# A change to a kernel

A Trainium2 kernel in raw Bass. Each change is traced through the code before it is run; then its result is given, and at the end why.

## The inputs

From the reference program:

~~~python
D_MODEL = 1024
BATCH = 1
SEQ = 1024
DEPTH = 1
DEC_BATCH = 1
DEC_SEQ = 512
PAST_LEN = 128
N_HEADS_M = 4
DH_M = 256
W_M = N_HEADS_M * DH_M
CHUNK = 64
N_HEADS_A = 16
N_KV_A = 4
GROUP_A = N_HEADS_A // N_KV_A
DH_A = 64
W_A = N_HEADS_A * DH_A
Q_BLOCK = 128
GRID_W = 64
AXIS_DIM = DH_A // 2
ROPE_THETA = 10000.0
EPS = 1e-6
SPLIT_SIZES = (W_M, W_M, W_M, W_M, W_M, 4 * N_HEADS_M,
               W_A, N_KV_A * DH_A, N_KV_A * DH_A, W_A, D_MODEL, D_MODEL)
N_IN_COLS = sum(SPLIT_SIZES)
kernel_name = "hybrid_mlstm_gqa_axial_encoder"
_drawn_inputs = setup_inputs
def setup_inputs(seed: int = 0) -> dict:
    key = jax.random.key(seed)
    ks = jax.random.split(key, 14)
    nrm = jax.random.normal
    x_prompt = nrm(ks[0], (BATCH, SEQ, D_MODEL), jnp.float32)
    x_sample = nrm(ks[1], (DEC_BATCH, DEC_SEQ, D_MODEL), jnp.float32)
    w_in = nrm(ks[2], (DEPTH, D_MODEL, N_IN_COLS), jnp.float32) * D_MODEL ** -0.5
    ib = 0.1 * nrm(ks[3], (DEPTH, 2, 1, N_HEADS_M), jnp.float32)
    fb = jnp.linspace(3.0, 6.0, N_HEADS_M, dtype=jnp.float32) + 0.1 * nrm(ks[4], (DEPTH, 2, 1, N_HEADS_M), jnp.float32)
    b_if = jnp.concatenate([ib, fb], axis=2)
    norm_pre = 1.0 + 0.05 * nrm(ks[5], (DEPTH, D_MODEL), jnp.float32)
    q_gain = 1.0 + 0.05 * nrm(ks[6], (DEPTH, DH_A), jnp.float32)
    k_gain = 1.0 + 0.05 * nrm(ks[7], (DEPTH, DH_A), jnp.float32)
    w_mo = nrm(ks[8], (DEPTH, W_M, D_MODEL), jnp.float32) * W_M ** -0.5
    w_ao = nrm(ks[9], (DEPTH, W_A, D_MODEL), jnp.float32) * W_A ** -0.5
    w_out = nrm(ks[10], (DEPTH, D_MODEL, D_MODEL), jnp.float32) * D_MODEL ** -0.5
    norm_final = 1.0 + 0.05 * nrm(ks[11], (D_MODEL,), jnp.float32)
    return {"x_prompt": x_prompt, "x_sample": x_sample, "w_in": w_in, "b_if": b_if,
            "norm_pre": norm_pre, "q_gain": q_gain, "k_gain": k_gain, "w_mo": w_mo,
            "w_ao": w_ao, "w_out": w_out, "norm_final": norm_final}
def setup_inputs(seed=0):
    import zlib
    import numpy as np
    out = dict(_drawn_inputs(seed))
    spreads = {}
    factors = {'q_gain': 8.0, 'k_gain': 8.0, 'w_ao': 2.946}
    for name, (base, spread) in spreads.items():
        noise = np.random.default_rng([zlib.crc32(name.encode()), seed]).standard_normal(out[name].shape)
        drawn = base * np.exp(spread * noise) if base else spread * noise
        out[name] = __import__('jax').numpy.asarray(drawn.astype(out[name].dtype))
    for name, factor in factors.items():
        out[name] = (out[name] * factor).astype(out[name].dtype)
    return out
~~~

## The kernel

This version passes the check below. Parts that the changes do not touch are left out, as marked.

~~~python
import concourse.bass as bass
from concourse import mybir
from contextlib import ExitStack
F32 = mybir.dt.float32
F32R = mybir.dt.float32r
ALU = mybir.AluOpType
ACT = mybir.ActivationFunctionType
AX = mybir.AxisListType
P = 128
D = 1024
SEQS = (1024, 512)
T = sum(SEQS)
TT = T // P
CH = 512
NCH = T // CH
KT = D // P
HM, DM = 4, 256
HA, KVA, DA = 16, 4, 64
GRP = HA // KVA
EPS = 1e-6
CREDIT = 1
W_M, W_A, W_KV = HM * DM, HA * DA, KVA * DA
# ... lines 23 to 28 left out
R_QM, R_OM, R_ZM, R_ZA, R_GM, R_END = 0, 2 * W_M, 3 * W_M, 4 * W_M, 4 * W_M + W_A, 4 * W_M + W_A + 2 * D
S_QA, S_KVA, S_VM, S_END = 0, W_A, W_A + 2 * W_KV, W_A + 2 * W_KV + W_M
UNIT = 512
CB = UNIT // P
NB = 6
NG = 12
QUADS = NG // 4
# ... lines 36 to 43 left out
    def sb(self, name, shape, dt=F32):
        return self.enter_context(self.nc.sbuf_tensor(f"{self.tag}_{name}", shape, dt))
    def pb(self, name, shape, dt=F32):
        return self.enter_context(self.nc.psum_tensor(f"{self.tag}_{name}", shape, dt))
    def sem(self, name):
        self.used.append(self.nc.alloc_semaphore(f"{self.tag}_{name}"))
        self.nc.gpsimd.sem_inc(self.used[-1], CREDIT)
        return self.used[-1]
    def sems(self, name, n):
        return [self.sem(f"{name}{i}") for i in range(n)]
# ... lines 54 to 60 left out
        self.act_hi = sc.sb("act_hi", [P, KT, T], F32R)
        self.act_lo = sc.sb("act_lo", [P, KT, T], F32R)
        self.w_hi = sc.sb("w_hi", [P, 2, KT, UNIT], F32R)
        self.w_lo = sc.sb("w_lo", [P, 2, KT, UNIT], F32R)
        self.raw = sc.sb("raw", [P, KT, UNIT])
        self.stage = sc.sb("stage", [P, QUADS, 4, CH])
        self.acc = [sc.pb(f"acc{b}", [P, CH]) for b in range(NB)]
        self.raw_loaded = sc.sem("raw_loaded")
        self.hi_split = sc.sems("hi_split", 2)
        self.lo_split = sc.sems("lo_split", 2)
        self.acc_full = sc.sems("acc_full", 2)
        self.evacuated = sc.sems("evacuated", NB)
        self.stored = sc.sems("stored", QUADS)
# ... lines 74 to 77 left out
        for _, late, kind, n in order:
# ... lines 79 to 87 left out
def load_unit(sp, g, w_cols, slot, pair, width=UNIT):
    sp.wait_ge(g.lo_split[1 - slot], CREDIT + KT * (pair + slot))
    sp.dma_start(g.raw[:, :, 0:width], w_cols).then_inc(g.raw_loaded, 16)
def split_hi_unit(nc, dve, g, slot, pair, width=UNIT):
# ... lines 92 to 95 left out
def split_lo_unit(nc, pool, g, slot, pair, width=UNIT):
# ... lines 97 to 100 left out
def product(nc, pe, out, stat_hi, stat_lo, mov_hi, mov_lo, before_k=None):
    for k in range(KT):
        if before_k:
            before_k(k)
        nc.tensor.matmul(out, stat_hi(k), mov_hi(k), start=(k == 0), stop=False)
        nc.tensor.matmul(out, stat_hi(k), mov_lo(k), start=False, stop=False)
        last = nc.tensor.matmul(out, stat_lo(k), mov_hi(k), start=False, stop=(k == KT - 1))
    return last
def multiply_unit(nc, pe, g, slot, pair, features, groups=NG, act_ready=None, before_group=None):
    for n in range(groups):
# ... lines 111 to 114 left out
        def before_k(k, n=n):
            if n == 0:
                pe.wait_ge(g.hi_split[slot], CREDIT + KT * pair + k + 1)
                pe.wait_ge(g.lo_split[slot], CREDIT + KT * pair + k + 1)
            if act_ready:
                act_ready(n, k)
        if features:
            c, cb = (n // CB, n % CB) if groups == NG else (n, 0)
# ... lines 123 to 130 left out
def drain_unit(nc, act, g, slot, pair, func, out_quad):
    unit = 2 * pair + slot
# ... lines 133 to 142 left out
def project(nc, x, w_in, norm_pre, p_feat, p_tok, gate_rows):
    with Scope(nc, "a") as sc:
        g = Gemm(sc)
        gain = sc.sb("gain", [P, D])
        ident = sc.sb("ident", [P, P])
        stat = sc.sb("stat", [P, 3, 4])
        flip = [sc.pb(f"flip{i}", [P, 4, P]) for i in range(2)]
        room = g.stage[:].rearrange("p a b c -> p (a b c)")
        xt = [room[:, j * D:(j + 1) * D] for j in range(3)]
        ht = [room[:, (3 + j) * D:(4 + j) * D] for j in range(3)]
        x_loaded = sc.sems("x_loaded", 3)
        gain_loaded = sc.sem("gain_loaded")
        ident_made = sc.sem("ident_made")
        squared = sc.sem("squared")
# ... lines 157 to 161 left out
        flipped_b = sc.sems("flipped_b", 3)
        act_hi_made = sc.sems("act_hi_made", 2)
        act_lo_made = sc.sems("act_lo_made", 2)
# ... lines 165 to 174 left out
        def over_pairs(eng, body):
            pair = 0
            for run in runs:
                if run[2] > 1:
                    with eng.Fori(0, run[2]) as i:
                        body(run, i + pair, i)
                else:
                    body(run, pair, 0)
                pair += run[2]
            return pair
        with nc.Block() as block:
            @block.sync
            def _(sp):
                sp.dma_start(gain[:], norm_pre.to_broadcast([P, D])).then_inc(gain_loaded, 16)
                for j in range(3):
                    sp.dma_start(xt[j], x[j * P:(j + 1) * P, :]).then_inc(x_loaded[j], 16)
                sp.dma_start(g.raw[:], w_cols[:, :, runs[0][1]:runs[0][1] + UNIT]).then_inc(g.raw_loaded, 16)
                with sp.Fori(1, TT // 3) as i:
                    for j in range(3):
                        sp.wait_ge(flipped_b[j], CREDIT + i)
                        sp.dma_start(xt[j], x[bass.ds(i * 3 * P + j * P, P), :]).then_inc(x_loaded[j], 16)
# ... lines 196 to 204 left out
            def _(pool):
                make_identity(nc, pool, ident, ident_made)
                pool.wait_ge(g.raw_loaded, CREDIT + 16)
                for k in range(KT):
                    nc.gpsimd.tensor_copy(g.w_hi[:, 0, k, :], g.raw[:, k, :]).then_inc(g.hi_split[0], 1)
# ... lines 210 to 248 left out
            def _(act):
# ... lines 250 to 267 left out
                def body(run, pair, i):
                    features, _, _, func, at = run
                    for slot in range(2):
                        if features:
                            rows = p_feat[bass.ds(i * 2 * UNIT + at + slot * UNIT, UNIT), :]
                            rows = rows.rearrange("(b p) t -> p b t", p=P)
# ... lines 274 to 322 left out
HALF = 32
def prepare_gates(nc, gate_rows, b_if, neg_max, floor, a_cols):
    with Scope(nc, "g") as sc:
        rows = 2 * HALF
# ... lines 327 to 332 left out
        a_out, m_out, f_out = (sc.sb(n, [rows, T]) for n in ("a_out", "m_out", "f_out"))
        cols = sc.sb("cols", [P, HM, NDIR, TT])
        ident = sc.sb("ident", [P, P])
        flip = [sc.pb(f"flip{i}", [P, TT // 2, rows]) for i in range(2)]
        ident_made, zeroed, loaded, chain, acts = (sc.sem(n) for n in
                                                   ("ident_made", "zeroed", "loaded", "chain", "acts"))
        a_final, m_final, f_final, flipped, cols_made, stored = (sc.sem(n) for n in (
            "a_final", "m_final", "f_final", "flipped", "cols_made", "stored"))
        fwd, bwd = slice(0, HALF), slice(HALF, rows)
        seqs, at = [], 0
        for n in SEQS:
            seqs.append(slice(at, at + n))
            at += n
        src = gate_rows.rearrange("(d g h) t -> d g h t", d=2, g=2)
        b_v = b_if.rearrange("l d g h -> (l d) g h")
        with nc.Block() as block:
            @block.sync
            def _(sp):
                sp.wait_ge(zeroed, CREDIT + 4)
                for d, r in ((0, 0), (1, HALF)):
                    sp.dma_start(i_raw[r:r + HM, :], src[d, 0]).then_inc(loaded, 16)
                    sp.dma_start(f_raw[r:r + HM, :], src[d, 1]).then_inc(loaded, 16)
                    sp.dma_start(i_bias[r:r + HM, :], b_v[d, 0].rearrange("(h o) -> h o", o=1)).then_inc(loaded, 16)
                    sp.dma_start(f_bias[r:r + HM, :], b_v[d, 1].rearrange("(h o) -> h o", o=1)).then_inc(loaded, 16)
                sp.wait_ge(m_final, CREDIT + 3)
                for d, r in ((0, HALF), (1, 0)):
                    sp.dma_start(neg_max[:, d, :], m_out[r:r + HM, :]).then_inc(stored, 16)
                sp.wait_ge(f_final, CREDIT + 3)
                for d, r in ((0, HALF), (1, 0)):
                    sp.dma_start(floor[:, d, :], f_out[r:r + HM, :]).then_inc(stored, 16)
                sp.wait_ge(cols_made, CREDIT + 4)
                sp.dma_start(a_cols.rearrange("h p d t -> p h d t"), cols[:]).then_inc(stored, 16)
                sp.wait_ge(stored, CREDIT + 16 * 5)
# ... lines 366 to 371 left out
            def _(dve):
                done = [0]
                def link(ins):
                    done[0] += 1
                    ins.then_inc(chain, 1)
# ... lines 377 to 431 left out
BLK = CH // P
# ... lines 433 to 437 left out
KQ_PIECES = [("k", 0), ("q", 0), ("k", 1), ("q", 1), ("k", 2), ("q", 2)]
# ... lines 439 to 462 left out
        for k, (engine, kind) in enumerate((("pe", "den"), ("act", "abs"), ("sp", "move"), ("dve", "invert"),
                                            ("sp", "keep"), ("sp", "spread"))):
# ... lines 465 to 482 left out
def mlstm(nc, p_feat, p_tok, neg_max, floor, a_cols, inverse, g_mem):
    with Scope(nc, "m") as sc:
# ... lines 485 to 500 left out
        w_hi = [sc.sb(f"w_hi{b}", [P, CH], F32R) for b in range(2)]
        w_lo = [sc.sb(f"w_lo{b}", [P, CH], F32R) for b in range(2)]
# ... lines 503 to 513 left out
        kq_loaded = sc.sems("kq_loaded", KQ_RING)
        v_loaded = sc.sem("v_loaded")
        nmax_loaded = sc.sems("nmax_loaded", NCH)
# ... lines 517 to 520 left out
        dec_made = sc.sems("dec_made", 2)
        weighed = sc.sems("weighed", 4)
# ... lines 523 to 525 left out
        floor_loaded = sc.sems("floor_loaded", NCH)
        max_made, inv_made, inv_stored = sc.sem("max_made"), sc.sem("inv_made"), sc.sem("inv_stored")
        norm_spread = sc.sems("norm_spread", NCH)
        scaled_part, scaled = sc.sem("scaled_part"), sc.sem("scaled")
        whi_made, wlo_made = sc.sems("whi_made", 2), sc.sems("wlo_made", 2)
        valued = sc.sems("valued", 2)
        out_read, out_made, out_stored = sc.sem("out_read"), sc.sem("out_made"), sc.sem("out_stored")
        wsum_count, n_w = {}, 0
        for n, (_, _, j, _) in enumerate(units):
            n_w += 1 if j is None else (3 if j < BLK - 1 else 2)
            wsum_count[n] = n_w
        WS = n_w
        def once_more(h):
            return not (isinstance(h, int) and h == 0)
        def piece(n, pc):
            return (slice(None), slice(None), slice(pc * CH, (pc + 1) * CH)) if n != "v" else \
                (slice(None), slice(pc * BLK, (pc + 1) * BLK), slice(None))
        def feat(row, h, c):
            v = p_feat[bass.ds(h * DM + row, DM), c * CH:(c + 1) * CH]
            return v.rearrange("(b p) t -> p b t", p=P)
        with nc.Block() as block:
            @block.sync
            def _(sp):
                def step(kind, c, h):
                    t = slice(c * CH, (c + 1) * CH)
                    if kind == "load kq":
                        m, (name, pc) = c, KQ_PIECES[c]
                        if m >= KQ_RING:
# ... lines 554 to 556 left out
                        sp.dma_start(raw_kq[m % KQ_RING][:], feat(R_QM + (W_M if name == "k" else 0), h, pc))\
# ... lines 558 to 607 left out
            def _(pool):
# ... lines 609 to 615 left out
                def step(kind, n, h):
                    if kind == "v low":
                        pool.wait_ge(v_hi, CREDIT + h * NCH + n + 1)
                        cut = piece("v", n)
# ... lines 620 to 646 left out
            def _(act):
                def step(kind, n, h):
                    if kind == "kq high":
                        name, pc = KQ_PIECES[n]
# ... lines 651 to 774 left out
            def _(pe):
                def kq_before(c, s):
                    return {0: 2 if s < BLK else 3, 1: 4, 2: 6}[c]
                def step(kind, n, h):
                    if kind == "scores":
# ... lines 780 to 783 left out
                        for d in range(2):
                            nc.tensor.matmul(scr[n % 4][:], hi["k"][:, d, src], hi["q"][:, d, t], start=(d == 0), stop=False)
                            nc.tensor.matmul(scr[n % 4][:], hi["k"][:, d, src], lo["q"][:, d, t], start=False, stop=False)
                            ins = nc.tensor.matmul(scr[n % 4][:], lo["k"][:, d, src], hi["q"][:, d, t], start=False, stop=(d == 1))
                        ins.then_inc(scored, 1)
                    elif kind == "den":
                        pe.wait_ge(wsum_step, CREDIT + h * WS + wsum_count[FIRST[n + 1] - 1])
                        pe.wait_ge(abs_made, CREDIT + h * NCH + n)
                        for d in range(NDIR):
                            ins = nc.tensor.matmul(den[:, d, :], ones[:], wsum[n][:, d, :], start=True, stop=True)
                        ins.then_inc(den_full, 1)
                    elif kind == "values":
# ... lines 796 to 802 left out
                        for d in range(2):
# ... lines 804 to 806 left out
                            ins = nc.tensor.matmul(hout[:, d, :], lo["v"][:, s, f], w_hi[par][:], start=False, stop=last)
# ... lines 808 to 810 left out
QK = HA + KVA
# ... lines 812 to 815 left out
        for engine, tick, kind in (
                ("sp", -0.7, "load"), ("dve", 0.0, "tables"), ("act", 0.0, "square"), ("dve", 0.15, "sum squares"),
                ("act", 0.3, "root"), ("dve", 0.35, "cosine"), ("dve", 0.4, "invert"), ("pool", 0.3, "sine"),
                ("dve", 0.75, "add"), ("pool", 0.85, "normalise"), ("act", 1.1, "high"), ("dve", 1.3, "low"),
                ("pe", 1.5, "transpose"), ("act", 1.6, "empty"), ("dve", 1.8, "empty"), ("sp", 2.0, "store")):
            plan[engine].append((tick + b, kind, b))
    return plan
def rotate(nc, p_tok, rope, q_gain, k_gain, stacks, v_stacks):
    with Scope(nc, "r") as sc:
# ... lines 825 to 828 left out
        stat = [sc.sb(f"stat{b}", [P, 3, QK]) for b in range(2)]
# ... lines 830 to 833 left out
        gain = sc.sb("gain", [P, 2, 2, DA])
# ... lines 835 to 838 left out
        loaded = sc.sems("loaded", 2)
        squared, summed, eps_added, rooted, rstd_made = (sc.sem(n) for n in (
            "squared", "summed", "eps_added", "rooted", "rstd_made"))
# ... lines 842 to 844 left out
        flipped = sc.sems("flipped", BANKS)
        emptied = sc.sems("emptied", BANKS)
        stored = sc.sems("stored", 2)
        halves = "p h (a b c) -> p h a b c"
        plan = rotation_plan()
        q_and_k = ((0, slice(0, HA)), (1, slice(HA, QK)))
        def at_start(i):
            return isinstance(i, int) and i == 0
        with nc.Block() as block:
            @block.sync
            def _(sp):
                for n, src in enumerate((q_gain, k_gain)):
                    sp.dma_start(gain[:, n, 0, :], src.to_broadcast([P, DA])).then_inc(gain_loaded, 16)
                def step(kind, b, i):
                    t, rows = i * 2 + b, bass.ds(i * (2 * P) + b * P, P)
                    if kind == "load":
                        if not at_start(i):
                            sp.wait_ge(stacked, CREDIT + 3 * t - 3)
                        sp.dma_start(x[b][:], p_tok[rows, S_QA:S_VM].rearrange("p (h d) -> p h d", d=DA))\
                            .then_inc(loaded[b], 16)
                        sp.dma_start(trig[b][:], rope[rows].rearrange("p (s d) -> p s d", d=DA)).then_inc(loaded[b], 16)
                    elif kind == "store":
                        sp.wait_ge(emptied[BY_ACT - 1], CREDIT + t + 1)
                        sp.wait_ge(emptied[BANKS - 1], CREDIT + t + 1)
                        sp.dma_start(stacks[:, :, rows].rearrange("n p t -> p n t"), flat[b][:]).then_inc(stored[b], 16)
                        sp.dma_start(v_stacks[rows], vst[b][:].rearrange("p h s d -> p h (s d)")).then_inc(stored[b], 16)
                over_turns(sp, plan["sp"], step, TT // 2, 2)
                for b in range(2):
                    sp.wait_ge(stored[b], CREDIT + 32 * (TT // 2))
            @block.gpsimd
            def _(pool):
# ... lines 876 to 882 left out
                def step(kind, b, i):
                    t = i * 2 + b
                    if kind == "sine":
                        pool.wait_ge(tab_made, CREDIT + 4 * t + 4)
                        pool.wait_ge(squared, CREDIT + t + 1)
# ... lines 888 to 999 left out
HEADS_IT = 4
UIT = NU * HEADS_IT
NCI = HEADS_IT * NCH
FLIPS = 3
QUARTERS = 4
def keys_of(q_tile):
    at = 0
# ... lines 1007 to 1041 left out
    for slot in range(2):
# ... lines 1043 to 1048 left out
def attend(nc, p_feat, stacks, v_stacks, g_att):
    with Scope(nc, "t") as sc:
# ... lines 1051 to 1067 left out
        qk_loaded = sc.sems("qk_loaded", 2)
        vg_loaded = sc.sems("vg_loaded", 2)
        scored = sc.sem("scored")
        max_made = sc.sem("max_made")
        exp_made = sc.sems("exp_made", 2)
        inv_made = sc.sem("inv_made")
        normed = sc.sem("normed")
        flipped = sc.sems("flipped", 3)
        hi_made, lo_made = sc.sems("hi_made", FLIPS), sc.sems("lo_made", FLIPS)
        multiplied = sc.sem("multiplied")
        low_made = sc.sem("low_made")
        summed = sc.sem("summed")
        gated, stored = sc.sem("gated"), sc.sems("stored", 2)
        before, per_slot = [], [0, 0, 0]
        for m, u in enumerate(units):
            before.append(per_slot[m % 3])
            per_slot[m % 3] += len(u[4])
        per_bank = [len(range(b, groups, FLIPS)) for b in range(FLIPS)]
        def place(m, i):
            return (slice(None), slice(4 * i, 4 * i + 4), slice((m % 4) * P, (m % 4 + 1) * P))
        with nc.Block() as block:
            @block.sync
            def _(sp):
                def step(kind, n, g):
                    first = isinstance(g, int) and g == 0
                    if kind == "load q and k":
                        s = n
                        if not first:
                            sp.wait_ge(scored, CREDIT + g * UIT - (1 - s) * (UIT // 2))
# ... lines 1097 to 1099 left out
                        for part in range(2):
                            sp.dma_start(k_t[s][:, part:part + 1, :].bitcast(F32),
                                         stacks[bass.ds(g + HA + part * KVA, 1)].rearrange("n p t -> p n t"))\
                                .then_inc(qk_loaded[s], 16)
                    elif kind == "load v and gate":
                        s = n
                        if not first:
                            sp.wait_ge(gated, CREDIT + g * NCI - (1 - s) * (NCI // 2))
                        v = v_stacks[:, bass.ds(g, 1), :].rearrange("(t p) o d -> p t (o d)", p=P)
                        sp.dma_start(v_t[s][:].bitcast(F32), v).then_inc(vg_loaded[s], 16)
                        rows = p_feat[bass.ds(g * (HEADS_IT * DA) + (R_ZA + 2 * s * DA), 2 * DA), :]
                        sp.dma_start(gate[s][:], rows.rearrange("(n p) t -> p n t", p=DA)).then_inc(vg_loaded[s], 16)
                    elif kind == "store":
                        hd, c = n // NCH, n % NCH
                        sp.wait_ge(gated, CREDIT + g * NCI + n + 1)
                        sp.dma_start(g_att[bass.ds(g * (HEADS_IT * DA) + hd * DA, DA), c * CH:(c + 1) * CH],
                                     att[n % 2][:]).then_inc(stored[n % 2], 16)
                over_turns(sp, plan["sp"], step, KVA, UIT)
                for b in range(2):
                    sp.wait_ge(stored[b], CREDIT + 16 * KVA * NCI // 2)
# ... lines 1120 to 1188 left out
            def _(pe):
                def step(kind, n, g):
                    if kind == "scores":
# ... lines 1192 to 1196 left out
                        for i in range(len(gs)):
                            keys = slice(first * P + i * CH, first * P + (i + 1) * CH)
                            for part in range(2):
                                ins = nc.tensor.matmul(scr[n % 2][:, i * CH:(i + 1) * CH],
                                                       q_t[s][:, hd % 2, q * P:(q + 1) * P],
                                                       k_t[s][:, part, keys], start=(part == 0), stop=(part == 1))
                        ins.then_inc(scored, 1)
                    elif kind == "transpose":
                        pe.wait_ge(normed, CREDIT + g * UIT + n + 1)
                        for i, x in enumerate(units[n][4]):
                            pe.wait_ge(lo_made[x % FLIPS], CREDIT + g * per_bank[x % FLIPS] + x // FLIPS)
                            for j in range(4):
                                ins = nc.tensor.transpose(flip[x % FLIPS][:, j, :],
                                                          prob[n % 3][:, (4 * i + j) * P:(4 * i + j + 1) * P], ident[:])
                            ins.then_inc(flipped[n % 3], 1)
                    elif kind == "values":
# ... lines 1213 to 1215 left out
                        if quarter == 0:
                            y = gs[-1]
                            pe.wait_ge(lo_made[y % FLIPS], CREDIT + g * per_bank[y % FLIPS] + y // FLIPS + 1)
                            pe.wait_ge(summed, CREDIT + g * NCI + ci)
                            if ci % (NCI // 2) == 0:
                                pe.wait_ge(vg_loaded[hd // 2], CREDIT + 32 * (g + 1))
                        for i in range(quarter * tiles // QUARTERS, (quarter + 1) * tiles // QUARTERS):
                            for part, pt in enumerate((pt_hi, pt_lo)):
                                ins = nc.tensor.matmul(out[:], v_t[hd // 2][:, first + i, :], pt[ci % 2][:, i, :],
                                                       start=(i == 0 and part == 0),
                                                       stop=(i == tiles - 1 and part == 1))
                        if quarter == QUARTERS - 1:
# ... lines 1228 to 1236 stand in the diff
        w_hi = sc.sb("w_hi", [P, 2, KT, UNIT], F32R)
# ... lines 1238 to 1331 stand in the diff
                        sp.dma_start(y[(t - 1) * P:t * P, :], yt[1 - b]).then_inc(y_stored[1 - b], 16)
                sp.wait_ge(normed, CREDIT + TT)
# ... lines 1334 to 1419 stand in the diff
                        .then_inc(mean_made, 1)
                    dve.wait_ge(root_made, CREDIT + t + 1)
                    nc.vector.reciprocal(stat[:, b, 3:4], stat[:, b, 2:3]).then_inc(rstd_made, 1)
                    dve.wait_ge(rstd_made, CREDIT + t + 1)
                    nc.vector.scalar_tensor_tensor(out=yt[b], in0=yt[b], scalar=stat[:, b, 3:4], in1=gain,
                                                   op0=ALU.mult, op1=ALU.mult).then_inc(normed, 1)
# ... lines 1426 to 1461 stand in the diff
    p_feat, p_tok = scratch("p_feat", R_END, T), scratch("p_tok", T, S_END)
    gate_rows = scratch("gate_rows", 4 * HM, T)
    neg_max, floor = scratch("neg_max", HM, NDIR, T), scratch("floor", HM, NDIR, T)
# ... lines 1465 to 1477 stand in the diff
    freqs = theta ** (-np.arange(0, DA // 2, 2, dtype=np.float32) / np.float32(DA // 2))
    out = np.zeros((T, 2, 2, 2, half), np.float32)
    for axis, at in enumerate((pos // grid_w, pos % grid_w)):
        angle = at.astype(np.float32)[:, None] * freqs.astype(np.float32)
        out[:, 0, axis, :] = np.cos(angle)[:, None]
        out[:, 1, axis, 0], out[:, 1, axis, 1] = -np.sin(angle), np.sin(angle)
    return out.reshape(T, 2 * DA)
def kernel(x_prompt, x_sample, w_in, b_if, norm_pre, q_gain, k_gain, w_mo, w_ao, w_out, norm_final):
    import numpy as np
    import concourse.bacc as bacc
    from concourse.bass_utils import run_bass_kernel_spmd
# ... lines 1489 to 1503 left out
~~~

## The check

Each version is built for the chip and then run in the instruction-level simulator with its race detector on. The run must end, and the outputs must be finite and agree with the reference within bounds. A version can fail by a data race, a semaphore race, a deadlock, NaN or inf, wrong values, a read of memory that it has not written, or a refusal by the build. The simulator fills memory that was never written with NaN and refuses most reads of bytes that still belong to an earlier tile.

## Change 1, to the kernel above

~~~diff
--- before.py
+++ after.py
@@ -1228,9 +1228,9 @@
                             ins.then_inc(multiplied, 1)
                 pe.wait_ge(ident_made, CREDIT + 2)
                 over_turns(pe, plan["pe"], step, KVA, UIT)
-STAGES = 3
+QBUFS = 3
 ACT_PCS = KT // 2
-def finish(nc, x, p_feat, g_mem, g_att, w_mo, w_ao, w_out, norm_final, part, merged, y):
+def finish(nc, x, p_feat, g_mem, g_att, w_mo, w_ao, w_out, norm_final, part, y):
     with Scope(nc, "f") as sc:
         act_hi = sc.sb("act_hi", [P, KT, T], F32R)
         act_lo = sc.sb("act_lo", [P, KT, T], F32R)
@@ -1238,94 +1238,128 @@
         w_lo = sc.sb("w_lo", [P, 2, KT, UNIT], F32R)
         raw = sc.sb("raw", [P, KT // 2, UNIT])
         act_raw = [sc.sb(f"act_raw{b}", [P, 2, CH]) for b in range(2)]
-        add = [sc.sb(f"add{b}", [P, CH]) for b in range(2)]
-        stage = sc.sb("stage", [P, QUADS, 4, CH])
+        add = sc.sb("add", [P, 2, CH])
+        stage = sc.sb("stage", [P, QBUFS, 4, CH])
         stat = sc.sb("stat", [P, 2, 4])
         acc = [sc.pb(f"acc{b}", [P, CH]) for b in range(NB)]
-        room = stage[:].rearrange("p a b c -> p (a b c)")
-        xt = [room[:, j * D:(j + 1) * D] for j in range(2)]
-        yt = [room[:, (2 + j) * D:(3 + j) * D] for j in range(2)]
-        gain, junk = room[:, 4 * D:5 * D], room[:, 5 * D:6 * D]
+        xt = [a[:].rearrange("p a b -> p (a b)") for a in act_raw]
+        yt = [stage[:, 0, 2 * b:2 * b + 2, :].rearrange("p a b -> p (a b)") for b in range(2)]
+        gain = add[:].rearrange("p a b -> p (a b)")
         raw_loaded = sc.sem("raw_loaded")
         w_hi_made, w_lo_made = sc.sem("w_hi_made"), sc.sem("w_lo_made")
         act_loaded = sc.sems("act_loaded", 2)
         act_hi_made = sc.sem("act_hi_made")
         act_lo_made = sc.sems("act_lo_made", 2)
-        acc_full = sc.sems("acc_full", 2)
+        acc_full = sc.sem("acc_full")
         evacuated = sc.sems("evacuated", NB)
-        gate_loaded = sc.sems("gate_loaded", QUADS)
-        add_loaded, gated, stored = sc.sems("add_loaded", 2), sc.sem("gated"), sc.sems("stored", QUADS)
+        gate_loaded = sc.sems("gate_loaded", QBUFS)
+        add_loaded, gated, stored = sc.sems("add_loaded", 2), sc.sem("gated"), sc.sems("stored", QBUFS)
         x_loaded, gain_loaded = sc.sems("x_loaded", 2), sc.sem("gain_loaded")
         summed, squared, mean_made, root_made, rstd_made, normed = (sc.sem(n) for n in (
             "summed", "squared", "mean_made", "root_made", "rstd_made", "normed"))
         y_stored = sc.sems("y_stored", 2)
-        UNITS_F = 2 * STAGES
-        PIECES_F = NCH * ACT_PCS
         weights = (w_mo, w_ao, w_out)
-        sources = (g_mem, g_att, merged)
+        sources = (g_mem, g_att)
+        PER_STAGE = CB * 2 * NCH
+        QS = 2 * NCH
+        firsts = [(s, c, slot, j) for s in range(2) for c in range(NCH) for slot in range(2) for j in range(CB)]
+        seconds = [(t, h) for h in range(2) for t in range(BLK)] + [(t, h) for t in range(BLK, TT) for h in range(2)]
+        second_no = {th: len(firsts) + n for n, th in enumerate(seconds)}
+        def unit(n, ks=range(KT)):
+            return [("w", n, 0, k) for k in ks]
+        def chunk(s, c, pieces=range(ACT_PCS)):
+            return [("a", s, c, i) for i in pieces]
+        lower, upper = range(KT // 2), range(KT // 2, KT)
+        splits = (unit(0, lower) + chunk(0, 0, (0, 1)) + unit(0, upper) + chunk(0, 0, (2, 3)) + unit(1)
+                  + chunk(0, 1) + chunk(0, 2) + chunk(1, 0) + chunk(1, 1) + unit(2) + unit(3) + chunk(1, 2)
+                  + chunk(2, 0) + chunk(2, 1) + unit(4) + unit(5) + chunk(2, 2))
         def fview(ap):
             return ap.rearrange("(b p) t -> p b t", p=P)
+        def piece_no(s, c, i):
+            return (s * NCH + c) * ACT_PCS + i
+        def act_cut(c, i):
+            return (slice(None), slice(2 * i, 2 * i + 2), slice(c * CH, (c + 1) * CH))
+        def source(s, c, i):
+            if s < 2:
+                return act_raw[piece_no(s, c, i) % 2][:]
+            return stage[:, (2 * c + i // 2) % QBUFS, 2 * (i % 2):2 * (i % 2) + 2, :]
+        def when_done(eng, s, c):
+            eng.wait_ge(acc_full, CREDIT + s * PER_STAGE + (c + 1) * 2 * CB)
         with nc.Block() as block:
             @block.sync
             def _(sp):
                 def load_half(n, h):
-                    s, slot = n // 2, n % 2
                     if 2 * n + h > 0:
                         sp.wait_ge(w_lo_made, CREDIT + (2 * n + h) * KT // 2)
-                    v = weights[s].rearrange("(k p) n -> p k n", p=P)
-                    sp.dma_start(raw[:], v[:, h * KT // 2:(h + 1) * KT // 2, slot * UNIT:(slot + 1) * UNIT])\
+                    v = weights[n // 2].rearrange("(k p) n -> p k n", p=P)
+                    sp.dma_start(raw[:], v[:, h * KT // 2:(h + 1) * KT // 2, n % 2 * UNIT:(n % 2 + 1) * UNIT])\
                         .then_inc(raw_loaded, 16)
-                def load_act(s, c):
-                    v = fview(sources[s])
-                    for i in range(ACT_PCS):
-                        pc = (s * NCH + c) * ACT_PCS + i
+                def load_act(s, c, pieces=range(ACT_PCS)):
+                    for i in pieces:
+                        pc = piece_no(s, c, i)
                         if pc >= 2:
                             sp.wait_ge(act_lo_made[pc % 2], CREDIT + pc // 2)
-                        sp.dma_start(act_raw[pc % 2][:], v[:, 2 * i:2 * i + 2, c * CH:(c + 1) * CH])\
+                        sp.dma_start(act_raw[pc % 2][:], fview(sources[s])[:, 2 * i:2 * i + 2, c * CH:(c + 1) * CH])\
                             .then_inc(act_loaded[pc % 2], 16)
+                def load_gate(qn):
+                    s, c, slot = qn // QS, qn % QS // 2, qn % 2
+                    row = R_GM + s * D + slot * UNIT
+                    sp.dma_start(stage[:, qn % QBUFS], fview(p_feat[row:row + UNIT, :])[:, :, c * CH:(c + 1) * CH])\
+                        .then_inc(gate_loaded[qn % QBUFS], 16)
+                def part_of(q):
+                    return fview(part[q % 2 * UNIT:(q % 2 + 1) * UNIT, :])[:, :, q // 2 * CH:(q // 2 + 1) * CH]
                 load_half(0, 0)
+                load_act(0, 0, (0, 1))
                 load_half(0, 1)
-                load_act(0, 0)
+                load_act(0, 0, (2, 3))
                 load_half(1, 0)
+                for q in range(QBUFS):
+                    load_gate(q)
+                load_half(1, 1)
                 load_act(0, 1)
                 load_act(0, 2)
-                for n in range(UNITS_F - 2):
-                    s, slot = n // 2, n % 2
-                    load_half(n + 1, 1)
-                    load_half(n + 2, 0)
-                    for c in range(NCH):
-                        if n:
-                            sp.wait_ge(stored[c], CREDIT + 16 * n)
-                        v = fview(p_feat[R_GM + s * D + slot * UNIT:R_GM + s * D + (slot + 1) * UNIT, :])
-                        sp.dma_start(stage[:, c], v[:, :, c * CH:(c + 1) * CH]).then_inc(gate_loaded[c], 16)
-                    for c in range(NCH):
-                        t = slice(c * CH, (c + 1) * CH)
-                        rows = slice(slot * UNIT, (slot + 1) * UNIT)
-                        if s == 1:
-                            if slot == 0 and c == 0:
-                                for q in range(QUADS):
-                                    sp.wait_ge(stored[q], CREDIT + 16 * 2)
-                            for j in range(4):
-                                m = (slot * NCH + c) * 4 + j
-                                if m >= 2:
-                                    sp.wait_ge(gated, CREDIT + 2 * NG + m - 1)
-                                at = slot * UNIT + j * P
-                                sp.dma_start(add[m % 2][:], part[at:at + P, t]).then_inc(add_loaded[m % 2], 16)
-                        sp.wait_ge(gated, CREDIT + n * NG + 4 * c + 4)
-                        dst = (part, merged)[s]
-                        sp.dma_start(fview(dst[rows, :])[:, :, t], stage[:, c]).then_inc(stored[c], 16)
-                        if slot == 1:
-                            if s == 1:
-                                sp.wait_ge(stored[c], CREDIT + 16 * 4)
-                            load_act(s + 1, c)
-                load_half(UNITS_F - 1, 1)
-                for q in range(QUADS):
-                    sp.wait_ge(stored[q], CREDIT + 16 * 4)
+                load_half(2, 0)
+                for q in range(QS):
+                    sp.wait_ge(gated, CREDIT + 4 * q + 4)
+                    sp.dma_start(part_of(q), stage[:, q % QBUFS]).then_inc(stored[q % QBUFS], 16)
+                    if q == 1:
+                        load_act(1, 0)
+                    if q == 3:
+                        load_act(1, 1)
+                    sp.wait_ge(stored[q % QBUFS], CREDIT + 16 * (q // QBUFS + 1))
+                    load_gate(q + QBUFS)
+                    if q == 4:
+                        load_half(2, 1)
+                        load_half(3, 0)
+                load_half(3, 1)
+                for q in range(QS):
+                    for j in range(4):
+                        m = 4 * q + j
+                        if m >= 2:
+                            sp.wait_ge(gated, CREDIT + PER_STAGE + m - 1)
+                        sp.dma_start(add[:, m % 2, :], part_of(q)[:, j, :]).then_inc(add_loaded[m % 2], 16)
+                    if q == 0:
+                        load_act(1, 2)
+                        load_half(4, 0)
+                    if q % 2 == 1:
+                        for n in (q - 1, q):
+                            if n + QBUFS < QS:
+                                for i in (2 * (n % 2), 2 * (n % 2) + 1):
+                                    pc = piece_no(2, n // 2, i)
+                                    sp.wait_ge(act_lo_made[pc % 2], CREDIT + pc // 2 + 1)
+                                load_gate(QS + n + QBUFS)
+                    if q == 4:
+                        load_half(4, 1)
+                        load_half(5, 0)
+                sp.wait_ge(gated, CREDIT + 2 * PER_STAGE)
                 sp.dma_start(gain, norm_final.to_broadcast([P, D])).then_inc(gain_loaded, 16)
+                load_half(5, 1)
                 for t in range(TT):
                     b = t % 2
-                    if t >= 2:
-                        sp.wait_ge(summed, CREDIT + t - 1)
+                    if t < 2:
+                        sp.wait_ge(act_lo_made[b], CREDIT + NCH * ACT_PCS)
+                    else:
+                        sp.wait_ge(squared, CREDIT + t - 1)
                     sp.dma_start(xt[b], x[t * P:(t + 1) * P, :]).then_inc(x_loaded[b], 16)
                     if t:
                         sp.wait_ge(normed, CREDIT + t)
@@ -1334,86 +1368,79 @@
                 sp.dma_start(y[(TT - 1) * P:, :], yt[(TT - 1) % 2]).then_inc(y_stored[(TT - 1) % 2], 16)
                 for b in range(2):
                     sp.wait_ge(y_stored[b], CREDIT + 16 * TT // 2)
-            def split_order(stage_no):
-                yield from (("w", 2 * stage_no, k) for k in range(KT))
-                if stage_no == 0:
-                    yield from (("a", 0, i) for i in range(ACT_PCS))
-                    yield from (("w", 1, k) for k in range(KT // 2))
-                    yield from (("a", c, i) for c in (1, 2) for i in range(ACT_PCS))
-                    yield from (("w", 1, k) for k in range(KT // 2, KT))
-                else:
-                    yield from (("a", c, i) for c in range(NCH) for i in range(ACT_PCS))
-                    yield from (("w", 2 * stage_no + 1, k) for k in range(KT))
             @block.gpsimd
             def _(pool):
-                for s in range(STAGES):
-                    for kind, n, k in split_order(s):
-                        if kind == "w":
-                            pool.wait_ge(w_hi_made, CREDIT + n * KT + k + 1)
-                            cut = (slice(None), n % 2, k, slice(None))
-                            nc.gpsimd.tensor_sub(w_lo[cut], raw[:, k % (KT // 2), :], w_hi[cut].bitcast(F32))\
-                                .then_inc(w_lo_made, 1)
-                        else:
-                            pc = (s * NCH + n) * ACT_PCS + k
-                            pool.wait_ge(act_hi_made, CREDIT + pc + 1)
-                            cut = (slice(None), slice(2 * k, 2 * k + 2), slice(n * CH, (n + 1) * CH))
-                            nc.gpsimd.tensor_sub(act_lo[cut], act_raw[pc % 2][:], act_hi[cut].bitcast(F32))\
-                                .then_inc(act_lo_made[pc % 2], 1)
+                for kind, s, c, k in splits:
+                    if kind == "w":
+                        pool.wait_ge(w_hi_made, CREDIT + s * KT + k + 1)
+                        cut = (slice(None), s % 2, k, slice(None))
+                        nc.gpsimd.tensor_sub(w_lo[cut], raw[:, k % (KT // 2), :], w_hi[cut].bitcast(F32))\
+                            .then_inc(w_lo_made, 1)
+                    elif (s, c) != (0, 0):
+                        pc = piece_no(s, c, k)
+                        pool.wait_ge(act_hi_made, CREDIT + pc + 1)
+                        nc.gpsimd.tensor_sub(act_lo[act_cut(c, k)], source(s, c, k),
+                                             act_hi[act_cut(c, k)].bitcast(F32)).then_inc(act_lo_made[pc % 2], 1)
             @block.scalar
             def _(act):
-                for s in range(STAGES):
-                    for kind, n, k in split_order(s):
-                        if kind == "w":
-                            act.wait_ge(raw_loaded, CREDIT + 16 * (2 * n + k // (KT // 2) + 1))
-                            if n >= 2:
-                                act.wait_ge(acc_full[n % 2], CREDIT + NG * (n // 2))
-                            nc.scalar.activation(w_hi[:, n % 2, k, :], raw[:, k % (KT // 2), :], ACT.Copy)\
-                                .then_inc(w_hi_made, 1)
+                for kind, s, c, k in splits:
+                    if kind == "w":
+                        act.wait_ge(raw_loaded, CREDIT + 16 * (2 * s + k // (KT // 2) + 1))
+                        if s >= 2 and k == 0:
+                            act.wait_ge(acc_full, CREDIT + s // 2 * PER_STAGE - (CB if s % 2 == 0 else 0))
+                        nc.scalar.activation(w_hi[:, s % 2, k, :], raw[:, k % (KT // 2), :], ACT.Copy)\
+                            .then_inc(w_hi_made, 1)
+                    else:
+                        pc = piece_no(s, c, k)
+                        if s < 2:
+                            act.wait_ge(act_loaded[pc % 2], CREDIT + 16 * (pc // 2 + 1))
                         else:
-                            pc = (s * NCH + n) * ACT_PCS + k
-                            act.wait_ge(act_loaded[pc % 2], CREDIT + 16 * (pc // 2 + 1))
-                            if s:
-                                act.wait_ge(acc_full[1], CREDIT + NG * (s - 1) + 4 * n + 4)
-                            cut = (slice(None), slice(2 * k, 2 * k + 2), slice(n * CH, (n + 1) * CH))
-                            nc.scalar.activation(act_hi[cut], act_raw[pc % 2][:], ACT.Copy).then_inc(act_hi_made, 1)
+                            act.wait_ge(gated, CREDIT + PER_STAGE + 4 * (2 * c + k // 2) + 4)
+                        if s:
+                            when_done(act, s - 1, c)
+                        nc.scalar.activation(act_hi[act_cut(c, k)], source(s, c, k), ACT.Copy).then_inc(act_hi_made, 1)
                 for t in range(TT):
                     b = t % 2
                     act.wait_ge(summed, CREDIT + t + 1)
-                    nc.scalar.activation(junk, yt[b], ACT.Square, accum_out=stat[:, b, 0:1]).then_inc(squared, 1)
+                    nc.scalar.activation(xt[b], yt[b], ACT.Square, accum_out=stat[:, b, 0:1]).then_inc(squared, 1)
                     act.wait_ge(mean_made, CREDIT + t + 1)
                     nc.scalar.activation(stat[:, b, 2:3], stat[:, b, 1:2], ACT.Sqrt).then_inc(root_made, 1)
             @block.vector
             def _(dve):
-                for n in range(UNITS_F - 2):
-                    s, slot = n // 2, n % 2
-                    for m in range(NG):
-                        c, j = m // 4, m % 4
-                        dve.wait_ge(gate_loaded[c], CREDIT + 16 * (n + 1))
-                        dve.wait_ge(acc_full[slot], CREDIT + NG * s + m + 1)
-                        ins = nc.vector.tensor_mul(stage[:, c, j, :], stage[:, c, j, :], acc[m % NB][:])\
-                            .then_inc(evacuated[m % NB], 1)
-                        if s == 0:
-                            dve.wait_ge(evacuated[m % NB], CREDIT + 2 * n + m // NB + 1)
-                            dve.sem_inc(gated, 1)
-                        else:
-                            a = slot * NG + m
-                            dve.wait_ge(add_loaded[a % 2], CREDIT + 16 * (a // 2 + 1))
-                            dve.wait_ge(evacuated[m % NB], CREDIT + 2 * n + m // NB + 1)
-                            nc.vector.tensor_add(stage[:, c, j, :], stage[:, c, j, :], add[a % 2][:]).then_inc(gated, 1)
+                for i in range(ACT_PCS):
+                    dve.wait_ge(act_hi_made, CREDIT + i + 1)
+                    nc.vector.tensor_sub(act_lo[act_cut(0, i)], source(0, 0, i), act_hi[act_cut(0, i)].bitcast(F32))\
+                        .then_inc(act_lo_made[i % 2], 1)
+                for m, (s, c, slot, j) in enumerate(firsts):
+                    qn = m // 4
+                    out = stage[:, qn % QBUFS, j, :]
+                    dve.wait_ge(gate_loaded[qn % QBUFS], CREDIT + 16 * (qn // QBUFS + 1))
+                    dve.wait_ge(acc_full, CREDIT + m + 1)
+                    nc.vector.tensor_mul(out, out, acc[m % NB][:]).then_inc(evacuated[m % NB], 1)
+                    if s == 0:
+                        dve.wait_ge(evacuated[m % NB], CREDIT + m // NB + 1)
+                        dve.sem_inc(gated, 1)
+                    else:
+                        a = m - PER_STAGE
+                        dve.wait_ge(add_loaded[a % 2], CREDIT + 16 * (a // 2 + 1))
+                        dve.wait_ge(evacuated[m % NB], CREDIT + m // NB + 1)
+                        nc.vector.tensor_add(out, out, add[:, a % 2, :]).then_inc(gated, 1)
                 dve.wait_ge(gain_loaded, CREDIT + 16)
+                pc = piece_no(2, 1, ACT_PCS - 1)
+                dve.wait_ge(act_lo_made[pc % 2], CREDIT + pc // 2 + 1)
                 for t in range(TT):
                     b = t % 2
                     dve.wait_ge(x_loaded[b], CREDIT + 16 * (t // 2 + 1))
                     if t >= 2:
                         dve.wait_ge(y_stored[b], CREDIT + 16 * (t // 2))
                     for h in range(2):
-                        m = 2 * t + h
-                        dve.wait_ge(acc_full[h], CREDIT + NG * 2 + t + 1)
+                        m = second_no[t, h]
+                        dve.wait_ge(acc_full, CREDIT + m + 1)
                         cols = slice(h * CH, (h + 1) * CH)
                         nc.vector.tensor_add(yt[b][:, cols], xt[b][:, cols], acc[m % NB][:]).then_inc(evacuated[m % NB], 1)
                     for h in range(2):
-                        m = 2 * t + h
-                        dve.wait_ge(evacuated[m % NB], CREDIT + 8 + m // NB + 1)
+                        m = second_no[t, h]
+                        dve.wait_ge(evacuated[m % NB], CREDIT + m // NB + 1)
                     dve.sem_inc(summed, 1)
                     dve.wait_ge(squared, CREDIT + t + 1)
                     nc.vector.tensor_scalar(stat[:, b, 1:2], stat[:, b, 0:1], 1.0 / D, EPS, ALU.mult, ALU.add)\
@@ -1426,36 +1453,30 @@
             @block.tensor
             def _(pe):
                 def act_ready(s, c, k):
-                    pc = (s * NCH + c) * ACT_PCS + k // 2
+                    pc = piece_no(s, c, k // 2)
                     pe.wait_ge(act_lo_made[pc % 2], CREDIT + pc // 2 + 1)
-                for n in range(UNITS_F - 2):
-                    s, slot = n // 2, n % 2
-                    for m in range(NG):
-                        c, cb = m // 4, m % 4
-                        if n or m >= NB:
-                            pe.wait_ge(evacuated[m % NB], CREDIT + 2 * n + m // NB)
-                        def before_k(k):
-                            if m == 0:
-                                pe.wait_ge(w_lo_made, CREDIT + n * KT + k + 1)
-                            if slot == 0 and cb == 0:
-                                act_ready(s, c, k)
-                        t, o = slice(c * CH, (c + 1) * CH), slice(cb * P, (cb + 1) * P)
-                        product(nc, pe, acc[m % NB][:], lambda k: w_hi[:, slot, k, o], lambda k: w_lo[:, slot, k, o],
-                                lambda k: act_hi[:, k, t], lambda k: act_lo[:, k, t], before_k)\
-                            .then_inc(acc_full[slot], 1)
-                for t in range(TT):
-                    for h in range(2):
-                        m = 2 * t + h
-                        pe.wait_ge(evacuated[m % NB], CREDIT + 8 + m // NB)
-                        def before_k(k):
-                            if t == 0:
-                                pe.wait_ge(w_lo_made, CREDIT + (4 + h) * KT + k + 1)
-                            if h == 0 and t % 4 == 0:
-                                act_ready(2, t // 4, k)
-                        o = slice(t * P, (t + 1) * P)
-                        product(nc, pe, acc[m % NB][:], lambda k: act_hi[:, k, o], lambda k: act_lo[:, k, o],
-                                lambda k: w_hi[:, h, k, :], lambda k: w_lo[:, h, k, :], before_k)\
-                            .then_inc(acc_full[h], 1)
+                for m, (s, c, slot, cb) in enumerate(firsts):
+                    if m >= NB:
+                        pe.wait_ge(evacuated[m % NB], CREDIT + m // NB)
+                    def before_k(k):
+                        if c == 0 and cb == 0:
+                            pe.wait_ge(w_lo_made, CREDIT + (2 * s + slot) * KT + k + 1)
+                        if slot == 0 and cb == 0:
+                            act_ready(s, c, k)
+                    t, o = slice(c * CH, (c + 1) * CH), slice(cb * P, (cb + 1) * P)
+                    product(nc, pe, acc[m % NB][:], lambda k: w_hi[:, slot, k, o], lambda k: w_lo[:, slot, k, o],
+                            lambda k: act_hi[:, k, t], lambda k: act_lo[:, k, t], before_k).then_inc(acc_full, 1)
+                for t, h in seconds:
+                    m = second_no[t, h]
+                    pe.wait_ge(evacuated[m % NB], CREDIT + m // NB)
+                    def before_k(k):
+                        if t == 0:
+                            pe.wait_ge(w_lo_made, CREDIT + (4 + h) * KT + k + 1)
+                        if h == 0 and t % BLK == 0:
+                            act_ready(2, t // BLK, k)
+                    o = slice(t * P, (t + 1) * P)
+                    product(nc, pe, acc[m % NB][:], lambda k: act_hi[:, k, o], lambda k: act_lo[:, k, o],
+                            lambda k: w_hi[:, h, k, :], lambda k: w_lo[:, h, k, :], before_k).then_inc(acc_full, 1)
 def encoder_layer(nc, x, w_in, b_if, norm_pre, q_gain, k_gain, w_mo, w_ao, w_out, norm_final, rope, y):
     def scratch(name, *shape):
         return nc.dram_tensor(name, shape, F32, kind="Internal").ap()
@@ -1465,13 +1486,13 @@
     a_cols = scratch("a_cols", HM, P, NDIR, TT)
     stacks, v_stacks = scratch("stacks", NST, P, T), scratch("v_stacks", T, KVA, P)
     g_mem, g_att = scratch("g_mem", W_M, T), scratch("g_att", W_A, T)
-    part, merged = scratch("part", D, T), scratch("merged", D, T)
+    part = scratch("part", D, T)
     project(nc, x, w_in, norm_pre, p_feat, p_tok, gate_rows)
     prepare_gates(nc, gate_rows, b_if, neg_max, floor, a_cols)
     mlstm(nc, p_feat, p_tok, neg_max, floor, a_cols, scratch("inverse", NDIR * CH), g_mem)
     rotate(nc, p_tok, rope, q_gain, k_gain, stacks, v_stacks)
     attend(nc, p_feat, stacks, v_stacks, g_att)
-    finish(nc, x, p_feat, g_mem, g_att, w_mo, w_ao, w_out, norm_final, part, merged, y)
+    finish(nc, x, p_feat, g_mem, g_att, w_mo, w_ao, w_out, norm_final, part, y)
 def rope_table(np):
     grid_w, half, theta = 64, DA // 4, 10000.0
     pos = np.concatenate([np.arange(n) for n in SEQS])
~~~

### Trace

1. The diff, in order.
 - `finish` loses `merged`; `STAGES` becomes `QBUFS = 3`.
 - `add` becomes one [P,2,CH] tensor and `stage` keeps its size. `xt` now lies on `act_raw`, `yt` on `stage[:, 0]` and `gain` on `add`; `junk` is gone.
 - `acc_full` becomes one semaphore, and `firsts`, `seconds` and `splits` fix new orders.
 - SP: new load and store order; stage 2 activations come from `stage` instead of DRAM.
 - Pool and ACT follow `splits`. DVE takes the low split of chunk (0,0).
 - DVE and PE loops are renumbered to m = 0..71. The caller drops `merged`.

2. Constants: KT=8, NCH=3, ACT_PCS=4, PER_STAGE=24, QS=6, NB=6. `firsts` has 48 entries. `seconds` gives (0..3,h0) = 48..51, (0..3,h1) = 52..55, then (4,0) = 56, (4,1) = 57, up to 71. SBUF does not grow, since `add` and `stage` keep their bytes. New operands are SBUF copies, subtractions and adds; Pool touches no PSUM.

3. Two engines now raise `act_lo_made`: can Pool's piece 4 count before DVE's piece 2? Piece 4 is loaded after `sp.wait_ge(act_lo_made[pc % 2], CREDIT + pc // 2)`, which is 2 and so covers pieces 0 and 2. Its high split waits for that load, and Pool waits `act_hi_made` 5. Piece 5 is the same on the other semaphore. The increments are ordered.

4. SP start-up. `load_half(0, 1)` waits `w_lo_made` 4, which `unit(0, lower)` gives. Pieces 2 and 3 wait for DVE's pieces 0 and 1. `load_half(1,0)` needs 8, which unit 0 gives; `load_half(1,1)` needs 12 and `load_half(2,0)` 16, both reachable because `splits` puts unit 1 right after chunk (0,0). Pieces 4..11 need only splits without an `acc_full` wait. Nothing here is circular.

5. First SP loop, q by q. q=0 waits gated 4, stores, waits `stored[0]` 16 and loads gate 3 into slot 0. q=1 waits 8, then `load_act(1, 0)`: piece 14 needs piece 12's low split, and ACT waits `acc_full` 8, already implied by gated 8. q=3: `load_act(1, 1)` needs `acc_full` 16, gated is 16. q=4: `load_half(2, 1)` needs `w_lo_made` 20, so unit 2 must pass ACT's wait 24 − 4 = 20; gated 20 implies it. `load_half(3,0)` needs 24, the rest of unit 2. q=5 loads gate 8. `load_half(3,1)` needs 28; unit 3 waits `acc_full` 24, reached.

6. Are those weight overwrites early? Slot 0 in stage 0 is last used at m=16..19, closed by 20; slot 1 at m=20..23, closed by 24. Unit 4 waits 44 (last slot 0 use is m=43) and unit 5 waits 48 (last is m=47). All exact.

7. Second SP loop. Add m waits `CREDIT + PER_STAGE + m - 1`, meaning add m−2 was consumed. `part` was read only after all six `stored` waits. After q=0, `load_act(1, 2)` needs chunk (1,1) low, and ACT must pass units 2 and 3, both loaded. At q=1, n=0 waits pieces 24 and 25 low; ACT needs gated 28 and `acc_full` 32. Adds 0..7 are issued by then, gates 6 and 7 are loaded, and PE m=31 needs only m=25 evacuated. n=1 needs gated 32, with add 7 issued. Gates 9 and 10 follow. At q=3, pieces 28 and 29 need gated 36 and `acc_full` 40; m=39 needs m=33 evacuated, from gate 8. Gate 11 follows; n=3 loads nothing.

8. At q=4, `load_half(4, 1)` needs `w_lo_made` 36. ACT first takes pieces 30 and 31 (gated 40, adds to 15 issued), then unit 4 at `acc_full` 44; m=43 needs m=37 evacuated, from gate 9. `load_half(5,0)` needs 40. After q=5 SP waits gated 48, with adds 20..23 issued and gate 11 loaded. `load_half(5,1)` needs 44; unit 5 lower waits `acc_full` 48. No cycle.

9. Does `source` name the right bytes? For stage 2, piece i takes slot (2c + i//2)%3 and rows 2(i%2), 2(i%2)+1. Gate qn = 6+2c+slot sits in qn%3, the same slot, and j counts the same 128-row blocks. The wait is 24 + 4(2c + k//2) + 4: 28 for the first pair, 48 for the last. `when_done(act, s - 1, c)` protects the old `act_hi` chunk. Contents and order hold.

10. The aliases. `xt[b]` on `act_raw[b]`: pieces 0..23 give twelve counts per parity, and SP waits `NCH * ACT_PCS` = 12. `gain` on `add` follows gated 48, the last add. `yt` on `stage[:, 0]`: the last user is chunk (2,1), pieces 30 and 31; chunk (2,2) uses slots 1 and 2.

11. DVE waits only piece 31 (`act_lo_made[1]` 16), yet `yt[0]` covers the rows of piece 30. Does that leave piece 30's Pool read open? Both subtractions are issued by Pool in order. The Trainium skill (GPSIMD Engine Reference) says a core starts its next instruction after finishing its share of the previous one, and completion needs all eight cores. Piece 31 complete therefore means every core has finished piece 30. ACT's reads precede through `act_hi_made`.

12. `seconds` against DVE, which takes m = 48, 52, 49, 53, 50, 54, 51, 55, 56, 57. Bank 0 sees 48, 54, 60; bank 1 sees 49, 55; bank 4 sees 52, 58. Within each bank the order matches PE's, so `m // NB + 1` counts stay right. Could DVE wait for 52 while PE is stuck? PE 48..53 need only 42..47 evacuated; 54 needs 48, which DVE takes first. Open.

13. PE operands for stage 2: (0,0) waits unit 4, (0,1) at m=52 waits unit 5, and t=4 and t=8 wait chunks 1 and 2. ACT reaches chunk (2,2) before its square loop and DVE need not be ahead for it. High splits are implied by the low counts.

14. Tail. ACT overwrites `xt[b]` with squares after `summed`, raised once both adds are complete. SP reloads after `squared` t−1, the count for tile t−2. DVE rewrites `yt[b]` after `y_stored[b]`, and its normalisation follows `squared`. At the last tile, t=11, x_loaded 96 and y_stored 80 are attainable.

15. Gate counts: qn=9 waits 64 on `gate_loaded[0]`, the loads 0, 3, 6 and 9, each issued after the former was consumed. `gated` switches from `sem_inc` to completion increments only after 24, and each early increment follows its `evacuated` wait. No semaphore has two unordered sources.

16. Weighing: no fault survives. The riskiest access is DVE's write of `yt[0]` over bytes Pool read for piece 30; `dve.wait_ge(act_lo_made[pc % 2], CREDIT + pc // 2 + 1)` with Pool's per-core order closes it. The forecast is that the version passes.

Verdict before the run: it passes the check (chance of passing: 86 in 100).

### Result

The version failed with a semaphore race.

~~~text
SemaphoreRace: DVE (I-16341) waits for semaphore $105 f_act_hi_made >= 2, which can be met by Pool (I-15694) (incremented it to 1), Activation (I-16103) (incremented it to 2) and also by Activation (I-16103) (incremented it to 2), Activation (I-16105) (incremented it to 3): on hardware the wait may pass after either.
~~~

## Trying a fix

DVE waits `act_hi_made >= 2` before its first low split. The increment to 1 by Pool (I-15694) is the credit that `sem` issues through `nc.gpsimd.sem_inc`; I-16103 and I-16105 are ACT's high splits of pieces 0 and 1. The two splits reach 2 without the credit. In the old kernel Pool alone waited on this semaphore, after its own credit. The change gives chunk (0,0) to DVE and, in `splits`, puts pieces 0 and 1 before `unit(0, upper)`. ACT has then waited only for `raw_loaded` 17 and `act_loaded`, whose credits Pool issues before this one. Pieces 2 and 3 follow `raw_loaded` 33, hence Pool's splits. The repair can order ACT's first increments after the credit. A wait for Pool's first `w_lo_made` increment does so, at the source, for every waiter. DVE's increments of `act_lo_made` need nothing: a second one on either semaphore follows SP's wait, which needs the credit.

~~~diff
--- before.py
+++ after.py
@@ -1399,4 +1399,6 @@
                         if s:
                             when_done(act, s - 1, c)
+                        elif pc == 0:
+                            act.wait_ge(w_lo_made, CREDIT + 1)
                         nc.scalar.activation(act_hi[act_cut(c, k)], source(s, c, k), ACT.Copy).then_inc(act_hi_made, 1)
                 for t in range(TT):
~~~

Pool raises `w_lo_made` only after all its credits, so ACT's pieces 0 and 1 now follow the credit of `act_hi_made`, and DVE's wait for 2 counts the credit and piece 0. No cycle arises: Pool's first low split needs only ACT's first weight split, issued earlier. No space is added. The remaining risk is a fault hidden so far, above all DVE's write of `yt[0]` after waiting for piece 31 only. Chance of passing: 84 in 100.

The patched version passed the check.

The run confirms that ordering ACT's first `act_hi_made` increments after the credit clears the message, and the check reports no other fault; the patched version was not run on a chip. One sentence before the run was too broad: Pool's credit of `w_lo_made` itself comes before that of `act_hi_made`, and it is the increment of Pool's first low split that follows every credit. The wait cures the ordering and keeps the change. ACT's pieces 0 and 1 may no longer run ahead of Pool's first low split of the weights. Ordering piece 1 alone would have been enough.

## Why change 1 failed

A wait must not be satisfiable by different sets of increments, and a starting credit raised by an engine is one of the increments. Before the change two things protected the line: the waiter's own program order put the credit first, and ACT split all of unit 0 before any activation piece.

For the named pair only the checker objects: without the credit, 2 means that both ACT pieces are complete, so DVE starts late, never early.

The trace in hindsight. Step 15 went wrong: "No semaphore has two unordered sources." It counted only increments inside the Block and took `CREDIT` as an initial value, although the printed `sem` shows a Pool instruction. Step 16's "no fault survives" inherits this error.

Step 3 came closest: it asked about "Two engines now raise `act_lo_made`" but never about who now waits on `act_hi_made`. Step 4 used `unit(0, lower)` to release `load_half(0, 1)`, without asking what ACT's pieces 0 and 1, which `splits` puts right behind it, still wait for.

Step 12 ended "Open" although its own lines close it: PE's m = 52 and 53 need only 46 and 47 evacuated, and DVE evacuates 48 before waiting for 52. The write of `yt[0]` that step 16 called the riskiest access raised nothing in the patched version.

To carry over. Where a semaphore's starting credit is itself an engine's increment, moving a wait to another engine or starting its producer earlier calls for a check that the credit is ordered before the wait, or that the other increments cannot reach the count without one that is ordered after the credit.
